# A change to a kernel

A Trainium2 kernel in Tile. Each change is traced through the code before it is run; then its result is given, and at the end why.

## The inputs

From the reference program:

~~~python
D_MODEL = 2048
BATCH = 1
SEQ = 512
DEPTH = 1
ATTN_WIDTH = D_MODEL // 2
HEAD_DIM_ATTN = 128
N_HEADS_ATTN = ATTN_WIDTH // HEAD_DIM_ATTN
DILATION_PATTERNS = ((128, 1), (512, 4), (2048, 16))
RET_WIDTH = D_MODEL // 2
N_HEADS_RET = 4
RET_V_DIM = RET_WIDTH // N_HEADS_RET
RET_QK_DIM = RET_V_DIM // 2
RET_CHUNK = 128
MIX_WIDTH = ATTN_WIDTH + RET_WIDTH
IN_SPLIT_SIZES = (ATTN_WIDTH, ATTN_WIDTH, ATTN_WIDTH, ATTN_WIDTH,
                  N_HEADS_RET * RET_QK_DIM, N_HEADS_RET * RET_QK_DIM, RET_WIDTH, RET_WIDTH)
IN_PROJ_WIDTH = sum(IN_SPLIT_SIZES)
IN_SPLIT_IDX = tuple(int(i) for i in np.cumsum(IN_SPLIT_SIZES)[:-1])
NORM_EPS = 1e-6
MASK_VALUE = -1e30
kernel_name = "hybrid_dilated_attn_retention_encoder"
_drawn_inputs = setup_inputs
def setup_inputs(seed: int = 0) -> dict:
    key = jax.random.key(seed)
    ks = jax.random.split(key, 10)
    f32 = jnp.float32
    x = jax.random.normal(ks[0], (BATCH, SEQ, D_MODEL), f32)
    c = jax.random.normal(ks[1], (BATCH, D_MODEL), f32)
    norm_gain = 1.0 + 0.02 * jax.random.normal(ks[2], (DEPTH, D_MODEL), f32)
    w_ada = 0.5 * D_MODEL ** -0.5 * jax.random.normal(ks[3], (DEPTH, D_MODEL, 3 * D_MODEL), f32)
    b_ada = 0.02 * jax.random.normal(ks[4], (DEPTH, 3 * D_MODEL), f32)
    w_in = D_MODEL ** -0.5 * jax.random.normal(ks[5], (DEPTH, D_MODEL, IN_PROJ_WIDTH), f32)
    w_out = MIX_WIDTH ** -0.5 * jax.random.normal(ks[6], (DEPTH, MIX_WIDTH, D_MODEL), f32)
    gamma = 1.0 - jnp.exp2(-5.0 - jnp.arange(N_HEADS_RET, dtype=f32))
    base_logit = jnp.log(gamma) - jnp.log1p(-gamma)
    ret_decay_logit_f = base_logit[None] + 0.1 * jax.random.normal(ks[7], (DEPTH, N_HEADS_RET), f32)
    ret_decay_logit_b = base_logit[None] + 0.1 * jax.random.normal(ks[8], (DEPTH, N_HEADS_RET), f32)
    final_gain = 1.0 + 0.02 * jax.random.normal(ks[9], (D_MODEL,), f32)
    return {"x": x, "c": c, "norm_gain": norm_gain, "w_ada": w_ada, "b_ada": b_ada,
            "w_in": w_in, "w_out": w_out, "ret_decay_logit_f": ret_decay_logit_f,
            "ret_decay_logit_b": ret_decay_logit_b, "final_gain": final_gain}
def setup_inputs(seed=0):
    import zlib
    import numpy as np
    out = dict(_drawn_inputs(seed))
    spreads = {}
    factors = {'norm_gain': 8.0, 'b_ada': 3.662, 'final_gain': 2.789}
    for name, (base, spread) in spreads.items():
        noise = np.random.default_rng([zlib.crc32(name.encode()), seed]).standard_normal(out[name].shape)
        drawn = base * np.exp(spread * noise) if base else spread * noise
        out[name] = __import__('jax').numpy.asarray(drawn.astype(out[name].dtype))
    for name, factor in factors.items():
        out[name] = (out[name] * factor).astype(out[name].dtype)
    return out
~~~

## The kernel

This version passes the check below.

~~~python
import math
from contextlib import ExitStack
import concourse.bass as bass
import concourse.tile as tile
from concourse import mybir
from concourse.masks import make_identity
from concourse._compat import with_exitstack
F32 = mybir.dt.float32
F32R = mybir.dt.float32r
I32 = mybir.dt.int32
AF = mybir.ActivationFunctionType
ALU = mybir.AluOpType
AX = mybir.AxisListType
PSUM = bass.MemoryType.PSUM
P = 128
D = 2048
S = 512
NT = S // P
NK = D // P
HD = 128
N_HEADS_A = 8
N_HEADS_R = 4
RET_V = 256
EPS = 1e-6
SLOPES = [2.0 ** (-8.0 * (h + 1.0) / N_HEADS_A) for h in range(N_HEADS_A)]
SCALE = HD ** -0.5
MASK = -1e30
TW = 2 * S - P
OFF = S - P
OFF_QA, OFF_KA, OFF_VA, OFF_ZA = 0, 1024, 2048, 3072
OFF_QR, OFF_KR, OFF_VR, OFF_ZR = 4096, 4608, 5120, 6144
UC = 256
CHUNKS = [1, 2, 2, 3, 4, 4]
N_PERSIST = 2
WARM = 7
ADA_SPAN = 0.5
TAB_SPAN = 16
WARM2 = 3
LAG = 3
RAW, WB, LOOK, LEAD, EB, YB = 3, 3, 2, 4, 1, 22
GR = 2
GATE_RATE = 0.9
N_FIRST = 13
AR = 3
@with_exitstack
def trunk_kernel(ctx, tc, x, c, norm_gain, w_ada, b_ada, w_in, w_out, dec_f, dec_b, final_gain, out):
    nc = tc.nc
    x2, o2 = x[0], out[0]
    wi, wo, wa = w_in[0], w_out[0], w_ada[0]
    const = ctx.enter_context(tc.tile_pool(name="const", bufs=1))
    wp = ctx.enter_context(tc.tile_pool(name="wp", bufs=2))
    psP = ctx.enter_context(tc.tile_pool(name="psP", bufs=4, space=PSUM))
    psA = ctx.enter_context(tc.tile_pool(name="psA", bufs=3, space=PSUM))
    psM = ctx.enter_context(tc.tile_pool(name="psM", bufs=1, space=PSUM))
    small = ctx.enter_context(tc.tile_pool(name="small", bufs=8))
    def bank(pool, nm):
        return pool.tile([P, 512], F32, tag="b", name=nm)
    turn = [0]
    def bank4(nm):
        turn[0] += 1
        return bank(psA if turn[0] % 4 else psM, nm)
    def f32(ap):
        return ap.bitcast(F32)
    def raw_tile():
        return wp.tile([P, 1024], F32, tag="raw", name="raw", bufs=RAW)
    def rsqrt_mean(dst, ss, inv_n, n):
        ms = small.tile([P, 4], F32, tag="ms", name="ms")
        nc.vector.tensor_scalar(ms[:, :n], ss, inv_n, EPS, op0=ALU.mult, op1=ALU.add)
        nc.gpsimd.tensor_tensor(dst, ms[:, :n], mhalf[:, :n], op=ALU.pow)
    def mm3(o, lh, ll, rh, rl, start, stop, swap=False):
        nc.tensor.matmul(o, lh, rh, start=start, stop=False, skip_group_check=True)
        for a, b in ((ll, rh), (lh, rl)) if swap else ((lh, rl), (ll, rh)):
            nc.tensor.matmul(o, a, b, start=False, stop=stop and b is (rl if swap else rh), skip_group_check=True)
    c_row = const.tile([NK, P], F32, name="c_row")
    nc.sync.dma_start(c_row, c.rearrange("b (k p) -> (b k) p", p=P))
    hp_scope = ExitStack()
    hp = hp_scope.enter_context(tc.tile_pool(name="hp", bufs=1, side="right"))
    hh = [hp.tile([P, S], F32R, name=f"hh{k}") for k in range(NK)]
    hl = [hp.tile([P, S], F32R, name=f"hl{k}") for k in range(NK)]
    xn_scope = ExitStack()
    xp = xn_scope.enter_context(tc.tile_pool(name="xp", bufs=1, side="right"))
    aap = xn_scope.enter_context(tc.tile_pool(name="aap", bufs=2, side="right"))
    ident = const.tile([P, P], F32, name="ident")
    make_identity(nc, ident)
    ones = const.tile([P, P], F32, name="ones")
    nc.gpsimd.memset(ones, 1.0)
    mhalf = const.tile([P, 4], F32, name="mhalf")
    nc.gpsimd.memset(mhalf, -0.5)
    mln2 = const.tile([P, 1], F32, name="mln2")
    nc.gpsimd.memset(mln2, -math.log(2.0))
    ps0 = bank(psM, "ps0")
    nc.tensor.transpose(ps0[:, 0:NK], c_row, ident[0:NK, 0:NK])
    ct = const.tile([P, NK], F32, name="ct")
    ce = const.tile([P, NK], F32, name="ce")
    nc.scalar.activation(ce, ps0[:, 0:NK], AF.Exp, scale=-1.0)
    nc.vector.tensor_scalar_add(ce, ce, 1.0)
    nc.vector.reciprocal(ce, ce)
    nc.vector.tensor_tensor(ct, ps0[:, 0:NK], ce, op=ALU.mult)
    av = const.tile([P, NK], F32, name="av")
    sv = const.tile([P, NK], F32, name="sv")
    md = const.tile([P, 2 * NK], F32, name="md")
    def ada_pieces(k0, nk):
        n = nk * P
        acc = aap.tile([P, 2, 4 * P], F32, tag="aacc", name="aacc")
        npc = max(1, 1024 // (2 * n))
        raws = {}
        def load(kr):
            raw = aap.tile([P, 1024], F32, tag="araw", name="araw", bufs=AR)
            rv = raw[:, : npc * 2 * n].rearrange("p (a b f) -> p a b f", a=npc, b=2)
            src = wa[kr * P : (kr + npc) * P, 0 : 2 * D].rearrange(
                "(a p) (b f) -> p a b f", p=P, b=2
            )[:, :, :, k0 * P : k0 * P + n]
            if npc == 1:
                nc.sync.dma_start(rv[:, 0], src[:, 0])
            else:
                for b in range(2):
                    nc.sync.dma_start(rv[:, :, b], src[:, :, b])
            raws[kr] = rv
        def add(kr):
            rv = raws[kr]
            for a in range(npc):
                if kr + a == 0:
                    nc.scalar.activation(acc[:, :, :n], rv[:, a], AF.Copy, scale=ct[:, 0:1])
                else:
                    nc.vector.scalar_tensor_tensor(
                        acc[:, :, :n], rv[:, a], ct[:, kr + a : kr + a + 1], acc[:, :, :n],
                        op0=ALU.mult, op1=ALU.add,
                    )
        def sums():
            ks = slice(k0, k0 + nk)
            for b in range(2):
                if b == 0 or nk > 2:
                    ps = bank(psM, "psm")
                    o = 0
                for j in range(nk):
                    cs = slice(o + j * P, o + (j + 1) * P)
                    nc.tensor.transpose(ps[:, cs], acc[:, b, j * P : (j + 1) * P], ident)
                for j in range(nk):
                    junk = aap.tile([P, S], F32, tag="ht", name="junk")[:, :P]
                    col = b * NK + k0 + j
                    cs = slice(o + j * P, o + (j + 1) * P)
                    nc.scalar.activation(junk, ps[:, cs], AF.Identity, accum_out=md[:, col : col + 1])
                o += nk * P
            nc.vector.tensor_tensor(sv[:, ks], md[:, ks], bg[:, ks], op=ALU.add)
            sl = slice(NK + k0, NK + k0 + nk)
            nc.vector.tensor_tensor(av[:, ks], md[:, sl], bg[:, sl], op=ALU.add)
            nc.vector.tensor_tensor(av[:, ks], av[:, ks], bg[:, 32 + k0 : 32 + k0 + nk], op=ALU.mult)
        def make_h(k):
            ps = bank(psM, "psx")
            for t in range(NT):
                nc.tensor.transpose(ps[:, t * P : (t + 1) * P], xn[t][:, k * P : (k + 1) * P], ident)
            tmp = aap.tile([P, S], F32, tag="ht", name="ht")
            nc.scalar.activation(hh[k], ps, AF.Identity, scale=av[:, k : k + 1], bias=sv[:, k : k + 1])
            if k:
                nc.scalar.activation(tmp, ps, AF.Identity, scale=av[:, k : k + 1], bias=sv[:, k : k + 1])
            else:
                nc.vector.tensor_scalar(
                    tmp, ps, av[:, k : k + 1], sv[:, k : k + 1], op0=ALU.mult, op1=ALU.add
                )
            nc.vector.tensor_tensor(hl[k], tmp, f32(hh[k]), op=ALU.subtract)
        def norm(t):
            v = xn[t][:, k0 * P : k0 * P + n]
            tc.keep_in_program_order(nc.scalar.activation(v, v, AF.Copy, scale=rsx[:, t : t + 1]))
        krs = list(range(0, NK, npc))
        def step(i):
            if i >= AR:
                add(krs[i - AR])
            if i < len(krs):
                load(krs[i])
        return (
            [(lambda i=i: step(i)) for i in range(len(krs) + AR)]
            + [(lambda t=t: norm(t)) for t in range(NT if k0 else 0)]
            + [sums]
            + [(lambda k=k: make_h(k)) for k in range(k0, k0 + nk)]
        )
    nxt = ada_pieces(0, CHUNKS[0])
    for f in nxt[: -1 - CHUNKS[0]]:
        f()
    bg_row = const.tile([48, P], F32, name="bg_row")
    nc.sync.dma_start(bg_row[0:32, :], b_ada[:, 0 : 2 * D].rearrange("b (k p) -> (b k) p", p=P))
    nc.sync.dma_start(bg_row[32:48, :], norm_gain.rearrange("b (k p) -> (b k) p", p=P))
    nc.tensor.transpose(ps0[:, 64:112], bg_row, ident[0:48, 0:48])
    bg = const.tile([P, 48], F32, name="bg")
    nc.vector.tensor_copy(bg, ps0[:, 64:112])
    nc.vector.tensor_scalar_add(bg[:, 16:32], bg[:, 16:32], 1.0)
    ssx = const.tile([P, NT, 3], F32, name="ssx")
    rsx = const.tile([P, NT], F32, name="rsx")
    xn = []
    cuts = [(0, 1024, D)] * (NT - 1) + [(0, 1024, 1536, D)]
    for t in range(NT):
        xt = xp.tile([P, D], F32, name=f"xt{t}")
        for a, b in zip(cuts[t], cuts[t][1:]):
            nc.sync.dma_start(xt[:, a:b], x2[t * P : (t + 1) * P, a:b])
        xn.append(xt)
    xk = CHUNKS[0] * P
    def warm_up(n, t):
        warm = bank(psA, "warm")
        for i in range(n):
            nc.tensor.matmul(
                warm[:, i % 4 * P : (i % 4 + 1) * P], xn[t][:, 0:P], ident,
                start=True, stop=True, skip_group_check=True,
            )
    for t in range(NT):
        for h, (a, b) in enumerate(zip(cuts[t], cuts[t][1:])):
            sq = aap.tile([P, 1024], F32, tag="araw", name="sq", bufs=AR)
            if t == NT - 1 and h == 0:
                nc.vector.tensor_tensor_reduce(
                    sq[:, : b - a], xn[t][:, a:b], xn[t][:, a:b], 1.0, 0.0, ALU.mult, ALU.add, ssx[:, t, 0:1]
                )
            else:
                nc.scalar.activation(sq[:, : b - a], xn[t][:, a:b], AF.Square, accum_out=ssx[:, t, h : h + 1])
        ms = small.tile([P, 3], F32, tag="ms2", name="ms2", bufs=2)
        nc.vector.tensor_scalar(ms[:, 0:1], ssx[:, t, 0:1], 1.0 / D, EPS, op0=ALU.mult, op1=ALU.add)
        for h in range(1, len(cuts[t]) - 1):
            nc.vector.scalar_tensor_tensor(
                ms[:, h : h + 1], ssx[:, t, h : h + 1], 1.0 / D, ms[:, h - 1 : h], op0=ALU.mult, op1=ALU.add
            )
        nc.gpsimd.tensor_tensor(rsx[:, t : t + 1], ms[:, h : h + 1], mhalf[:, 0:1], op=ALU.pow)
        nc.vector.tensor_scalar_mul(xn[t][:, :xk], xn[t][:, :xk], rsx[:, t : t + 1])
        if t == 1:
            nxt[-1 - CHUNKS[0]]()
            warm_up(WARM, 1)
    for f in nxt[-CHUNKS[0] :]:
        f()
    warm_up(WARM2, NT - 1)
    dlt = const.tile([P, TW], F32, name="dlt")
    lcn = const.tile([P, TW], F32, name="lcn")
    lg = const.tile([P, 8], F32, name="lg")
    nlg = const.tile([P, 8], F32, name="nlg")
    def table_pieces(scratch):
        V = nc.vector
        t2 = scratch[:, 0:TW]
        tf = scratch[:, TW : 2 * TW]
        ti = tf.bitcast(I32)
        def p0():
            nc.gpsimd.iota(ti, pattern=[[1, TW]], base=-OFF, channel_multiplier=-1)
            V.tensor_copy(dlt, ti)
            nc.scalar.activation(lcn, dlt, AF.Abs)
        def p1():
            V.tensor_single_scalar(t2, lcn, 256.0, op=ALU.is_le)
            V.tensor_single_scalar(lcn, lcn, 64.0, op=ALU.is_le)
        def p2():
            V.tensor_single_scalar(ti, ti, 15, op=ALU.bitwise_and)
            V.scalar_tensor_tensor(lcn, ti, 0.0, lcn, op0=ALU.is_equal, op1=ALU.add)
        def p3():
            V.tensor_single_scalar(ti, ti, 3, op=ALU.bitwise_and)
            V.scalar_tensor_tensor(t2, ti, 0.0, t2, op0=ALU.is_equal, op1=ALU.mult)
        def p4():
            V.tensor_tensor(lcn, lcn, t2, op=ALU.add)
            V.tensor_scalar(t2, lcn, 2.0, math.log(2.0), op0=ALU.is_equal, op1=ALU.mult)
        def p5():
            V.tensor_scalar(tf, lcn, 3.0, math.log(3.0), op0=ALU.is_equal, op1=ALU.mult)
            V.tensor_tensor(t2, t2, tf, op=ALU.add)
        def p6():
            V.tensor_scalar(tf, lcn, 0.0, MASK, op0=ALU.is_equal, op1=ALU.mult)
            V.tensor_tensor(lcn, t2, tf, op=ALU.add)
        def p7():
            dec = pools["w"].tile([P, 8], F32, name="dec")
            nc.sync.dma_start(dec[:, 0:4], dec_f[0:1, :].to_broadcast([P, 4]))
            nc.sync.dma_start(dec[:, 4:8], dec_b[0:1, :].to_broadcast([P, 4]))
            e8 = small.tile([P, 8], F32, tag="e8", name="e8", bufs=1)
            z8 = small.tile([P, 8], F32, tag="z8", name="z8", bufs=1)
            q8 = small.tile([P, 8], F32, tag="q8", name="q8", bufs=1)
            nc.scalar.activation(e8, dec, AF.Abs)
            nc.scalar.activation(e8, e8, AF.Exp, scale=-1.0)
            V.tensor_scalar_add(z8, e8, 2.0)
            V.reciprocal(z8, z8)
            V.tensor_tensor(z8, z8, e8, op=ALU.mult)
            V.tensor_tensor(q8, z8, z8, op=ALU.mult)
            V.memset(lg, 1.0 / 19.0)
            for n in range(17, 0, -2):
                V.tensor_tensor(lg, lg, q8, op=ALU.mult)
                V.tensor_scalar_add(lg, lg, 1.0 / n)
            V.tensor_tensor(lg, lg, z8, op=ALU.mult)
            V.tensor_single_scalar(e8, dec, 0.0, op=ALU.min)
            V.scalar_tensor_tensor(lg, lg, -2.0, e8, op0=ALU.mult, op1=ALU.add)
            V.tensor_scalar_mul(nlg, lg, -1.0)
        return [p0, p1, p2, p3, p4, p5, p6, p7]
    yp = ctx.enter_context(tc.tile_pool(name="yp", bufs=YB))
    ytiles = [None] * NK
    def y_new(k):
        ytiles[k] = yp.tile([P, S], F32, tag="y", name=f"y{k}")
        return ytiles[k]
    queue = []
    pending = []
    hold_queue = False
    def conv(src, n):
        hi = wp.tile([P, 512], F32R, tag="whi", name="whi", bufs=WB)
        lo = wp.tile([P, 512], F32R, tag="wlo", name="wlo", bufs=WB)
        dh, dl = hi[:, :n], lo[:, :n]
        if len(src.shape) == 3:
            dh = dh.rearrange("p (k f) -> p k f", k=src.shape[1])
            dl = dl.rearrange("p (k f) -> p k f", k=src.shape[1])
        nc.scalar.copy(dh, src)
        nc.vector.tensor_tensor(dl, src, f32(dh), op=ALU.subtract)
        return hi, lo
    def shared_conv(c0s, k0, nk):
        m = len(c0s)
        lo_c = min(c0s)
        st = {}
        def ld():
            if "raw" not in st:
                raw = raw_tile()
                rv = raw[:, : nk * m * UC].rearrange("p (k f) -> p k f", k=nk)
                nc.sync.dma_start(
                    rv,
                    wi[k0 * P : (k0 + nk) * P, lo_c : lo_c + m * UC].rearrange("(k p) f -> p k f", p=P),
                )
                st["raw"] = rv
        def cv(j):
            off = (c0s[j] - lo_c) // UC
            if nk == 1:
                if off // 2 not in st:
                    a, b = off // 2 * 512, min(off // 2 * 512 + 512, m * UC)
                    st[off // 2] = conv(st["raw"][:, 0, a:b], b - a)
                w = st[off // 2]
                o = off % 2 * UC
                return w[0][:, o : o + UC], w[1][:, o : o + UC]
            return conv(st["raw"][:, :, off * UC : (off + 1) * UC], nk * UC)
        return [(ld, lambda j=j: cv(j)) for j in range(m)]
    def run_queue():
        while queue:
            f = queue.pop(0)
            if f is None:
                return
            f()
    loaded = []
    def feed(item):
        if item is not None:
            if item["load"]:
                item["load"]()
            loaded.append(item)
        if len(loaded) > (LEAD if item is not None else 0):
            it = loaded.pop(0)
            pending.append((it, it["conv"]()))
        if len(pending) > (LOOK if item is not None else 0):
            flush_one()
    def flush_one():
        item, wt = pending.pop(0)
        item["mm"](wt)
        if not hold_queue:
            run_queue()
    def flush():
        while loaded or pending:
            feed(None)
    def unit_items(mode, c0, k0, nk, pss, start, stop, post, cvf=None):
        items = []
        hold = {}
        ks = list(range(k0, k0 + nk))
        for a in range(0, nk, 2):
            kk = ks[a : a + 2]
            def ld(a=a):
                m = min(4, nk - a)
                raw = raw_tile()
                nc.sync.dma_start(
                    raw[:, : m * UC].rearrange("p (k f) -> p k f", k=m),
                    wi[(k0 + a) * P : (k0 + a + m) * P, c0 : c0 + UC].rearrange(
                        "(k p) f -> p k f", p=P
                    ),
                )
                hold["raw", a] = raw
            def cv(a=a, kk=kk):
                return conv(hold["raw", a // 4 * 4][:, (a % 4) * UC : (a % 4 + len(kk)) * UC], len(kk) * UC)
            def mm(wt, kk=kk, last=(a + 2 >= nk)):
                if "ps" not in hold:
                    hold["ps"] = pss()
                ps = hold["ps"]
                wh = wt[0].rearrange("p (k f) -> p k f", f=UC)
                wl = wt[1].rearrange("p (k f) -> p k f", f=UC)
                if mode == "T":
                    for ft in range(2):
                        fs = slice(ft * P, (ft + 1) * P)
                        for j, k in enumerate(kk):
                            mm3(
                                ps[ft], wh[:, j, fs], wl[:, j, fs], hh[k], hl[k],
                                start and k == k0, stop and k == k0 + nk - 1, k == 0,
                            )
                else:
                    for t in range(NT):
                        o = ps[t // 2][:, (t % 2) * UC : (t % 2 + 1) * UC]
                        ts = slice(t * P, (t + 1) * P)
                        for j, k in enumerate(kk):
                            mm3(
                                o, hh[k][:, ts], hl[k][:, ts], wh[:, j, :], wl[:, j, :],
                                start and k == k0 and t % 2 == 0, stop and k == k0 + nk - 1,
                            )
                if last:
                    post(ps)
            items.append({"load": cvf[0] if cvf else ld if a % 4 == 0 else None, "conv": cvf[1] if cvf else cv, "mm": mm})
        return items
    pools = {}
    cur = {}
    def split(hi, lo, src, scale=1.0):
        nc.scalar.activation(hi, src, AF.Copy, scale=scale)
        if scale == 1.0:
            nc.vector.tensor_tensor(lo, src, f32(hi), op=ALU.subtract)
        else:
            nc.vector.scalar_tensor_tensor(lo, src, scale, f32(hi), op0=ALU.mult, op1=ALU.subtract)
    def ev_split(key, scale, g):
        def ev(srcs):
            for i in range(2):
                h = pools["w"].tile([P, 512], F32R, tag=f"{key}h{i}", name=f"{key}h{i}", bufs=1)
                l = pools["w"].tile([P, 512], F32R, tag=f"{key}l{i}", name=f"{key}l{i}", bufs=1)
                split(h, l, srcs[i], scale)
                cur[f"{key}h{i}", g], cur[f"{key}l{i}", g] = h, l
        return ev
    spare = {}
    def ev_v(g, alt=False):
        def ev(srcs):
            if alt:
                if "v" not in spare:
                    spare["v"] = [yp.tile([P, 512], F32R, tag="y", name=f"vx{i}") for i in range(4)]
                h, l = spare["v"][:2], spare["v"][2:]
            else:
                h = [pools["w"].tile([P, 512], F32R, tag=f"vh{i}", name=f"vh{i}", bufs=1) for i in range(2)]
                l = [pools["w"].tile([P, 512], F32R, tag=f"vl{i}", name=f"vl{i}", bufs=1) for i in range(2)]
            for i in range(2):
                split(h[i], l[i], srcs[i])
            cur["vh", g], cur["vl", g] = h, l
        return ev
    def vpart(v, j, es=slice(0, UC)):
        return v[j // 2][:, j % 2 * UC : (j % 2 + 1) * UC][:, es]
    def ev_z(g, alt=False):
        def ev(srcs):
            if alt and "g" not in spare:
                spare["g"] = [yp.tile([P, 512], F32, tag="y", name=f"gx{i}") for i in range(2)]
            for i in range(2):
                if alt:
                    s = spare["g"][i]
                else:
                    s = pools["w"].tile([P, 512], F32, tag=f"g{i}", name=f"g{i}", bufs=1)
                e = pools["w"].tile([P, 512], F32, tag="e", name="e", bufs=EB)
                nc.scalar.activation(s, srcs[i], AF.Exp, bias=mln2)
                nc.scalar.activation(e, srcs[i], AF.Abs)
                nc.scalar.activation(e, e, AF.Tanh, scale=0.5)
                nc.vector.scalar_tensor_tensor(s, s, 0.5, srcs[i], op0=ALU.min, op1=ALU.mult)
                nc.vector.scalar_tensor_tensor(s, e, 1.0, s, op0=ALU.add, op1=ALU.mult)
                cur[f"g{i}", g] = s
        return ev
    def pair_units(g):
        return {
            "q": ("T", OFF_QA + g * UC, ev_split("q", SCALE, g)),
            "k": ("T", OFF_KA + g * UC, ev_split("k", 1.0, g)),
            "v": ("N", OFF_VA + g * UC, ev_v(g)),
            "z": ("T", OFF_ZA + g * UC, ev_z(g)),
        }
    def attention(hd, i2):
        st = {}
        def begin():
            for n in ("qh", "ql", "kh", "kl", "g"):
                st[n] = cur[f"{n}{i2}", hd // 2]
            st["vh"], st["vl"] = cur["vh", hd // 2], cur["vl", hd // 2]
            wk = pools["w"]
            ad = wk.tile([P, TW], F32, tag="tab", name="ad", bufs=1)
            nc.scalar.activation(ad, dlt, AF.Abs, scale=SLOPES[hd])
            nc.vector.tensor_tensor(ad, lcn, ad, op=ALU.subtract)
            st["ad"] = ad
            st["pth"] = wk.tile([P, NT, S], F32R, tag="pth", name="pth", bufs=1)
            st["ptl"] = wk.tile([P, NT, S], F32R, tag="ptl", name="ptl", bufs=1)
        def scores(tiles):
            wk = pools["w"]
            pts = []
            for i in tiles:
                qs = slice(i * P, (i + 1) * P)
                sp = bank4("sp")
                mm3(sp, st["qh"][:, qs], st["ql"][:, qs], st["kh"], st["kl"], True, True)
                pt = wk.tile([P, S], F32, tag="p", name="pt", bufs=2)
                nm = small.tile([P, 1], F32, tag="nm", name="nm")
                den = small.tile([P, 1], F32, tag="den", name="den")
                nc.vector.tensor_tensor_reduce(
                    pt, sp, st["ad"][:, OFF - P * i : OFF - P * i + S], -1.0, 3.0e38, ALU.add, ALU.min, nm
                )
                nc.scalar.activation(pt, pt, AF.Exp, scale=-1.0, bias=nm, accum_out=den)
                pts.append((pt, den))
            for pt, den in pts:
                nc.vector.reciprocal(den, den)
                nc.vector.tensor_scalar_mul(pt, pt, den)
            st["p"] = list(zip(tiles, pts))
        def trans():
            for i, (pt, den) in st["p"]:
                qs = slice(i * P, (i + 1) * P)
                tp_ = bank4("tp")
                for j in range(NT):
                    nc.tensor.transpose(tp_[:, j * P : (j + 1) * P], pt[:, j * P : (j + 1) * P], ident)
                tv = tp_.rearrange("p (j t) -> p j t", j=NT)
                nc.scalar.copy(st["pth"][:, :, qs], tv)
                nc.vector.tensor_tensor(
                    st["ptl"][:, :, qs], tv, f32(st["pth"][:, :, qs]), op=ALU.subtract
                )
        def pv():
            op = bank4("op")
            es = slice(i2 * P, (i2 + 1) * P)
            for j in range(NT):
                mm3(
                    op, vpart(st["vh"], j, es), vpart(st["vl"], j, es),
                    st["pth"][:, j, :], st["ptl"][:, j, :], j == 0, j == NT - 1,
                )
            nc.vector.tensor_tensor(y_new(hd), op, st["g"], op=ALU.mult)
        return [
            begin, lambda: scores((0, 1)), None, None, trans, lambda: scores((2, 3)), None, None,
            trans, None, None, pv, None,
        ]
    def retention(r, i2, part="all"):
        st = {}
        def begin():
            for n in ("qh", "ql", "kh", "kl"):
                st[n] = cur[f"{n}{i2}", 10 + r // 2]
            st["vh"], st["vl"] = cur["vh", 20 + r], cur["vl", 20 + r]
            wk = pools["w"]
            dt = wk.tile([P, TW], F32, tag="tab", name="dt", bufs=1)
            nc.vector.tensor_scalar_mul(dt, dlt, lg[:, r : r + 1])
            nc.vector.scalar_tensor_tensor(
                dt, dlt, nlg[:, 4 + r : 5 + r], dt, op0=ALU.mult, op1=ALU.min
            )
            nc.scalar.activation(dt, dt, AF.Exp)
            nc.vector.scalar_tensor_tensor(dt, dlt, 0.0, dt, op0=ALU.is_equal, op1=ALU.add)
            st["dt"] = dt
            st["pth"] = wk.tile([P, NT, S], F32R, tag="pth", name="pth", bufs=1)
            st["ptl"] = wk.tile([P, NT, S], F32R, tag="ptl", name="ptl", bufs=1)
            st["ss"] = small.tile([P, 4], F32, tag="ss", name="ss")
            st["ops"] = []
        def scores(tiles):
            wk = pools["w"]
            for j in tiles:
                js = slice(j * P, (j + 1) * P)
                sp = bank4("sp")
                mm3(sp, st["kh"][:, js], st["kl"][:, js], st["qh"], st["ql"], True, True)
                pt = wk.tile([P, S], F32, tag="p", name="pt", bufs=2)
                nc.vector.tensor_tensor(pt, sp, st["dt"][:, OFF - P * j : OFF - P * j + S], op=ALU.mult)
                nc.scalar.copy(st["pth"][:, j, :], pt)
                nc.vector.tensor_tensor(st["ptl"][:, j, :], pt, f32(st["pth"][:, j, :]), op=ALU.subtract)
        def pv(b):
            op = bank4("op")
            st["ops"].append(op)
            for i in (2 * b, 2 * b + 1):
                o = op[:, (i % 2) * RET_V : (i % 2 + 1) * RET_V]
                ts = slice(i * P, (i + 1) * P)
                for j in range(NT):
                    mm3(
                        o, st["pth"][:, j, ts], st["ptl"][:, j, ts], vpart(st["vh"], j), vpart(st["vl"], j),
                        j == 0 and i % 2 == 0, j == NT - 1,
                    )
            for i in (2 * b, 2 * b + 1):
                o = op[:, (i % 2) * RET_V : (i % 2 + 1) * RET_V]
                sc = pools["w"].tile([P, RET_V], F32, tag="yn", name="sc", bufs=2)
                nc.scalar.activation(sc, o, AF.Square, accum_out=st["ss"][:, i : i + 1])
            if b == 1:
                st["rs"] = small.tile([P, 4], F32, tag="rs", name="rs")
                rsqrt_mean(st["rs"], st["ss"], 1.0 / RET_V, 4)
        def fin():
            tps = [bank4("tp") for _ in range(2)]
            for i in range(NT):
                o = st["ops"][i // 2][:, (i % 2) * RET_V : (i % 2 + 1) * RET_V]
                gsrc = cur[f"g{i // 2}", 20 + r][:, (i % 2) * RET_V : (i % 2 + 1) * RET_V]
                yn = pools["w"].tile([P, RET_V], F32, tag="yn", name="yn", bufs=2)
                nc.vector.scalar_tensor_tensor(
                    yn, o, st["rs"][:, i : i + 1], gsrc, op0=ALU.mult, op1=ALU.mult
                )
                for f in range(2):
                    nc.tensor.transpose(
                        tps[f][:, i * P : (i + 1) * P], yn[:, f * P : (f + 1) * P], ident
                    )
            for f in range(2):
                y = y_new(8 + 2 * r + f)
                if f:
                    nc.scalar.copy(y, tps[f])
                else:
                    nc.vector.tensor_copy(y, tps[f])
        first = [
            begin, lambda: scores((0, 1)), None, lambda: scores((2, 3)), None, None,
            lambda: pv(0), None, lambda: pv(1), None,
        ]
        return first, [fin, None]
    def heads(g):
        return attention(2 * g, 0) + attention(2 * g + 1, 1)
    pu = [pair_units(g) for g in range(4)]
    ph1 = [pu[g][n] for g in range(4) for n in "qkvz"][:N_FIRST]
    NU = len(ph1)
    persist = [[bank(psP, "pp") for _ in range(2)] for u in range(N_PERSIST)]
    accs = {}
    begun = set()
    keep_now = {}
    GROUPS = [[0], [1]] + [list(range(i, NU, 4)) for i in (2, 3, 4, 5)]
    ORDER = [u for g in GROUPS for u in g]
    for u in range(N_PERSIST, NU):
        accs[u] = [yp.tile([P, 512], F32, tag="y", name=f"acc{u}_{i}") for i in range(2)]
    wk_scope = ExitStack()
    k0 = 0
    agenda = {}
    fed = 0
    def plan(fs, start, span):
        for i, f in enumerate(fs):
            agenda.setdefault(start + (i * span) // len(fs), []).append(f)
    def open_wk():
        xn_scope.close()
        pools["w"] = wk_scope.enter_context(tc.tile_pool(name="wk", bufs=1))
        tabs = pools["w"].tile([P, NT * S], F32, tag="pth", name="tabs", bufs=1)
        plan(table_pieces(tabs), fed + 1, TAB_SPAN)
    def feed_next(item):
        nonlocal fed
        feed(item)
        fed += 1
        for f in agenda.pop(fed - 1, ()):
            f()
    for ci, nk in enumerate(CHUNKS):
        lastc = ci == len(CHUNKS) - 1
        items = []
        order = ORDER
        if (len(CHUNKS) - 1 - ci) % 2:
            order = order[::-1]
        if lastc:
            order = list(range(NU))
        cvs = {}
        if nk <= 2:
            for g in GROUPS:
                per = 4 // nk
                for i in range(0, len(g), per):
                    part = g[i : i + per]
                    for u, f in zip(part, shared_conv([ph1[u][1] for u in part], k0, nk)):
                        cvs[u] = f
        loose = [u for u in order if u >= N_PERSIST]
        kept, keep_now = keep_now, {} if lastc else {loose[-1]: None}
        for u in order:
            mode, c0, ev = ph1[u]
            def post(ps, u=u, ev=ev, lastc=lastc, keep_now=keep_now):
                if u in keep_now:
                    keep_now[u] = ps
                    return
                if u >= N_PERSIST:
                    for i in range(2):
                        if u not in begun:
                            nc.scalar.copy(accs[u][i], ps[i])
                        else:
                            nc.vector.tensor_tensor(accs[u][i], accs[u][i], ps[i], op=ALU.add)
                    begun.add(u)
                if lastc:
                    src = accs[u] if u >= N_PERSIST else ps
                    if u < 4:
                        ev(src)
                    else:
                        queue.append(lambda: ev(src))
                    if u % 4 == 3:
                        queue.extend(heads(u // 4))
            if u < N_PERSIST:
                pss = lambda u=u: persist[u]
                start, stop = ci == 0, lastc
            elif u in kept:
                pss = lambda u=u, kept=kept: kept[u]
                start, stop = False, u not in keep_now
            else:
                pss = lambda: [bank(psA, "pw") for _ in range(2)]
                start, stop = True, u not in keep_now
            items += unit_items(mode, c0, k0, nk, pss, start, stop, post, cvs.get(u))
        if not lastc:
            n2 = CHUNKS[ci + 1]
            nxt = []
            for i in range(0, n2, 4):
                nxt += ada_pieces(k0 + nk + i, min(4, n2 - i))
            before_last = ci == len(CHUNKS) - 2
            span = int(len(items) * ADA_SPAN) if before_last else len(items)
            plan(nxt, fed + LAG, span)
            if before_last:
                agenda.setdefault(fed + LAG + span, []).append(open_wk)
        for it in items:
            feed_next(it)
        k0 += nk
    def gate_pieces(h):
        st = {}
        gs = slice(2 * D + h * 512, 2 * D + (h + 1) * 512)
        def load(kr):
            raws[h * NK + kr] = pools["w"].tile([P, 512], F32, tag="graw", name="graw", bufs=GR)
            GQ.dma_start(raws[h * NK + kr], wa[kr * P : (kr + 1) * P, gs])
        def add(kr):
            raw = raws[h * NK + kr]
            if kr == 0:
                st["acc"] = pools["w"].tile([P, 512], F32, tag="gacc", name="gacc", bufs=1)
                nc.vector.tensor_scalar_mul(st["acc"], raw, ct[:, 0:1])
            else:
                nc.vector.scalar_tensor_tensor(
                    st["acc"], raw, ct[:, kr : kr + 1], st["acc"], op0=ALU.mult, op1=ALU.add
                )
        def total():
            row = pools["w"].tile([1, 512], F32, tag="grow", name="grow", bufs=1)
            nc.sync.dma_start(row, b_ada[0:1, gs])
            ps = bank4("psg")[0:1, :]
            nc.tensor.matmul(ps, ones[:, 0:1], st["acc"], start=True, stop=True)
            nc.vector.tensor_tensor(row, row, ps, op=ALU.add)
            nc.sync.dma_start(grow_d[0:1, h * 512 : (h + 1) * 512], row)
        return load, add, total
    dramp = ctx.enter_context(tc.tile_pool(name="dramp", bufs=1, space=bass.MemoryType.DRAM))
    grow_d = dramp.tile([1, D], F32, name="grow_d")
    raws = {}
    GQ = nc.sync
    gate = []
    gp = [gate_pieces(h) for h in range(4)]
    for n in range(4 * NK + GR):
        def step(n=n):
            if n >= GR:
                gp[(n - GR) // NK][1]((n - GR) % NK)
            if n < 4 * NK:
                gp[n // NK][0](n % NK)
        gate.append(step)
        if n >= GR and (n - GR) % NK == NK - 1:
            gate.extend([None, gp[(n - GR) // NK][2]])
    gcount = [0]
    n_gate = len(gate)
    def some_gate(due):
        gcount[0] += 1
        while gate and (due is None or gcount[0] * GATE_RATE >= n_gate - len(gate)):
            f = gate.pop(0)
            if f is not None:
                f()
            if due is not None:
                break
    held = []
    def whole(mode, c0, post):
        def pss():
            while len(held) > 1:
                f = queue.pop(0)
                if f is not None:
                    f()
            held.append(c0)
            return [bank(psP, "pp") for _ in range(2)]
        for it in unit_items(mode, c0, 0, NK, pss, True, True, post):
            feed_next(it)
            if c0 >= OFF_QR:
                some_gate(True)
    def run_unit(unit, after=()):
        mode, c0, ev = unit
        def post(ps):
            def evac():
                ev(ps)
                held.pop(0)
            queue.append(evac)
            queue.extend(after)
        whole(mode, c0, post)
    rest = [pu[g][n] for g in range(4) for n in "qkvz"][N_FIRST:]
    for i, u in enumerate(rest):
        run_unit(u, heads(3) if i == len(rest) - 1 else ())
    rq = [("T", OFF_QR + i * UC, ev_split("q", 1.0, 10 + i)) for i in range(2)]
    rk = [("T", OFF_KR + i * UC, ev_split("k", SCALE, 10 + i)) for i in range(2)]
    rv = [("N", OFF_VR + i * UC, ev_v(20 + i, i % 2 == 1)) for i in range(4)]
    rz = [("N", OFF_ZR + i * UC, ev_z(20 + i, i % 2 == 1)) for i in range(4)]
    ra = [retention(r, r % 2) for r in range(4)]
    run_unit(rv[0])
    run_unit(rz[0])
    run_unit(rq[0])
    run_unit(rk[0], ra[0][0] + ra[0][1])
    run_unit(rv[1])
    run_unit(rz[1], ra[1][0] + ra[1][1])
    run_unit(rv[2])
    run_unit(rq[1])
    run_unit(rk[1], ra[2][0])
    run_unit(rz[2], [None, None] + ra[2][1])
    run_unit(rv[3], ra[3][0])
    run_unit(rz[3], ra[3][1])
    def out_items(c0, n, pss, post):
        items = []
        hold = {}
        per = 1024 // n
        for k in range(0, NK, 512 // n):
            kk = list(range(k, k + 512 // n))
            def ld(kk=kk):
                raw = raw_tile()
                nc.sync.dma_start(
                    raw.rearrange("p (k f) -> p k f", k=per),
                    wo[kk[0] * P : (kk[0] + per) * P, c0 : c0 + n].rearrange("(k p) f -> p k f", p=P),
                )
                hold["raw", kk[0]] = raw
            def cv(kk=kk):
                return conv(hold["raw", kk[0] // per * per][:, (kk[0] % per) * n : (kk[0] % per) * n + 512], 512)
            def mm(wt, kk=kk):
                if "ps" not in hold:
                    hold["ps"] = pss()
                wh = wt[0].rearrange("p (k f) -> p k f", f=n)
                wl = wt[1].rearrange("p (k f) -> p k f", f=n)
                for t in range(NT):
                    ts = slice(t * P, (t + 1) * P)
                    for j, k in enumerate(kk):
                        o, st_ = hold["ps"][t]
                        mm3(
                            o, yh[k][:, ts], yl[k][:, ts], wh[:, j, :], wl[:, j, :],
                            k == 0 and st_, k == NK - 1,
                        )
                if kk[-1] == NK - 1:
                    post([o for o, _ in hold["ps"]])
            items.append({"load": ld if kk[0] % per == 0 else None, "conv": cv, "mm": mm})
        return items
    def post_g(dg, outs):
        for t in range(NT):
            queue.extend([lambda t=t: finish(t, dg * 512, 512, outs[t], dg), None])
    def ysplit(k):
        nc.scalar.copy(yh[k], ytiles[k])
        nc.vector.tensor_tensor(yl[k], ytiles[k], f32(yh[k]), op=ALU.subtract)
    some_gate(None)
    g0 = out_items(0, 512, lambda: [(bank(psP, "po"), True) for _ in range(NT)], lambda o: post_g(0, o))
    nf = LEAD + LOOK
    for n, it in enumerate(g0[:nf]):
        hold_queue = n == nf - 1
        feed(it)
    y0 = raw_tile()
    yh, yl = [y0[:, 0:S].bitcast(F32R)], [y0[:, S : 2 * S].bitcast(F32R)]
    ysplit(0)
    hp_scope.close()
    opA = ctx.enter_context(tc.tile_pool(name="opA", bufs=1, side="right"))
    for k in range(NK):
        hi = opA.tile([P, S], F32R, name=f"yh{k}")
        lo = opA.tile([P, S], F32R, name=f"yl{k}")
        if k:
            yh.append(hi)
            yl.append(lo)
        else:
            y0 = hi, lo
    mm_first = g0[0]["mm"]
    def first(wt):
        mm_first(wt)
        yh[0], yl[0] = y0
    g0[0]["mm"] = first
    for k in range(1, 3):
        ysplit(k)
    ny = 3
    hold_queue = False
    run_queue()
    while queue and nf < len(g0):
        feed(g0[nf])
        nf += 1
        ysplit(ny)
        ny += 1
    while queue:
        run_queue()
    wk_scope.close()
    opB = ctx.enter_context(tc.tile_pool(name="opB", bufs=1))
    res = []
    for t in range(NT):
        res.append(opB.tile([P, D], F32, name=f"res{t}"))
    fbc = opB.tile([P, D], F32, name="fbc")
    gbc = opB.tile([P, D], F32, name="gbc")
    ssf = opB.tile([P, NT, 5], F32, name="ssf")
    sst = opB.tile([P, NT], F32, name="sst")
    rsf = opB.tile([P, NT], F32, name="rsf")
    def columns(g):
        cs = slice(g * 512, (g + 1) * 512)
        fg = final_gain.rearrange("(a d) -> a d", a=1)
        return (
            [lambda: nc.sync.dma_start(gbc[:, cs], grow_d[0:1, cs].to_broadcast([P, 512]))]
            + [lambda t=t: nc.sync.dma_start(res[t][:, cs], x2[t * P : (t + 1) * P, cs]) for t in range(NT)]
            + [lambda: nc.sync.dma_start(fbc[:, cs], fg[0:1, cs].to_broadcast([P, 512]))]
        )
    def finish(t, c0, n, ps, slot):
        cs = slice(c0, c0 + n)
        tmp = opB.tile([P, 512], F32, tag="otmp", name="otmp", bufs=2)
        nc.vector.tensor_tensor(tmp[:, :n], ps, gbc[:, cs], op=ALU.mult)
        nc.vector.tensor_tensor(res[t][:, cs], res[t][:, cs], tmp[:, :n], op=ALU.add)
        ss = ssf[:, t, slot : slot + 1]
        if slot < 4:
            nc.scalar.activation(tmp[:, :n], res[t][:, cs], AF.Square, accum_out=ss)
        else:
            nc.vector.tensor_tensor_reduce(
                tmp[:, :n], res[t][:, cs], res[t][:, cs], 1.0, 0.0, ALU.mult, ALU.add, ss
            )
        if slot == 3:
            nc.vector.reduce_sum(sst[:, t : t + 1], ssf[:, t, 0:4], axis=AX.X)
            nc.vector.tensor_scalar(sst[:, t : t + 1], sst[:, t : t + 1], 1.0 / D, EPS, op0=ALU.mult, op1=ALU.add)
        if slot == 4:
            ms = small.tile([P, 4], F32, tag="ms", name="ms")
            nc.vector.scalar_tensor_tensor(
                ms[:, 0:1], ss, 1.0 / D, sst[:, t : t + 1], op0=ALU.mult, op1=ALU.add
            )
            nc.gpsimd.tensor_tensor(rsf[:, t : t + 1], ms[:, 0:1], mhalf[:, 0:1], op=ALU.pow)
        nc.vector.tensor_tensor(res[t][:, cs], res[t][:, cs], fbc[:, cs], op=ALU.mult)
    def store(t):
        for j in range(4):
            v = res[t][:, j * 512 : (j + 1) * 512]
            if j == 1:
                nc.scalar.activation(v, v, AF.Copy, scale=rsf[:, t : t + 1])
            else:
                nc.vector.tensor_scalar_mul(v, v, rsf[:, t : t + 1])
            (nc.scalar if j % 2 else nc.sync).dma_start(o2[t * P : (t + 1) * P, j * 512 : (j + 1) * 512], v)
    def run_items(items, side):
        done = 0
        for n, it in enumerate(items):
            feed(it)
            upto = min(len(side), (len(side) * (n + 1) + len(items) - 1) // len(items))
            for f in side[done:upto]:
                f()
            done = upto
    side = [lambda k=k: ysplit(k) for k in [*range(ny, NK), 0]] + columns(0)
    def last_load(k, i):
        if i == 0:
            raw = raw_tile()
            nc.sync.dma_start(
                raw.rearrange("p (k f) -> p k f", k=4),
                wo[k * P : (k + 4) * P, 1792:2048].rearrange("(k p) f -> p k f", p=P),
            )
            hold_ll["raw"] = raw
        raw = hold_ll["raw"]
        hi = yp.tile([P, 512], F32R, tag="y", name="lhi")
        lo = yp.tile([P, 512], F32R, tag="y", name="llo")
        nc.scalar.copy(hi, raw[:, i * 512 : (i + 1) * 512])
        nc.vector.tensor_tensor(lo, raw[:, i * 512 : (i + 1) * 512], f32(hi), op=ALU.subtract)
        keep.append((hi.rearrange("p (k f) -> p k f", k=2), lo.rearrange("p (k f) -> p k f", k=2)))
    keep = []
    hold_ll = {}
    ll = [lambda k=k, i=i: last_load(k, i) for k in range(0, NK, 4) for i in range(2)]
    sides = [side, columns(1) + columns(2), ll[:5] + columns(3), ll[5:]]
    run_items(g0[nf:], sides[0])
    for dg in (1, 2):
        own = (lambda nm: bank(psP, nm)) if dg == 2 else bank4
        run_items(
            out_items(
                dg * 512, 512, lambda own=own: [(own("po"), True) for _ in range(NT)],
                lambda o, dg=dg: post_g(dg, o),
            ),
            sides[dg],
        )
    def halves():
        b = [bank4("po") for _ in range(2)]
        return [(b[t // 2][:, (t % 2) * 256 : (t % 2 + 1) * 256], t % 2 == 0) for t in range(NT)]
    def post3(outs):
        for t in range(NT):
            queue.extend([lambda t=t: finish(t, 1536, 256, outs[t], 3), None])
    run_items(out_items(1536, 256, halves, post3), sides[3])
    flush()
    while queue:
        run_queue()
    for t in range(NT):
        ts = slice(t * P, (t + 1) * P)
        ps = bank(psP, "po")[:, :256]
        for k in range(NK):
            wh, wl = keep[k // 2]
            mm3(ps, yh[k][:, ts], yl[k][:, ts], wh[:, k % 2, :], wl[:, k % 2, :], k == 0, k == NK - 1)
        finish(t, 1792, 256, ps, 4)
        store(t)
_INS = ["x", "c", "norm_gain", "w_ada", "b_ada", "w_in", "w_out",
        "ret_decay_logit_f", "ret_decay_logit_b", "final_gain"]
def kernel(**inputs):
    import numpy as _np
    import concourse.bacc as _bacc
    import concourse.tile as _tile
    from concourse import mybir as _mybir
    from concourse.bass_utils import run_bass_kernel_spmd as _run
    nc = _bacc.Bacc("TRN2", target_bir_lowering=False, num_devices=1)
    arrays, args = {}, []
    for name in _INS:
        a = _np.ascontiguousarray(inputs[name])
        arrays[f"in_{name}_dram"] = a
        args.append(nc.dram_tensor(f"in_{name}_dram", a.shape, _mybir.dt.from_np(a.dtype), kind="ExternalInput").ap())
    args.append(nc.dram_tensor("out_0_dram", (1, S, D), F32, kind="ExternalOutput").ap())
    with _tile.TileContext(nc) as tc:
        trunk_kernel(tc, *args)
    r = _run(nc, [arrays], core_ids=[0])
    return r.results[0]["out_0_dram"]
~~~

## The check

Each version is built for the chip and then run in the instruction-level simulator with its race detector on. The run must end, and the outputs must be finite and agree with the reference within bounds. A version can fail by a data race, a semaphore race, a deadlock, NaN or inf, wrong values, a read of memory that it has not written, or a refusal by the build. The simulator fills memory that was never written with NaN and refuses most reads of bytes that still belong to an earlier tile. Tile gives a tile its slot at its first write; tiles of one tag take their slots in the order in which the code first writes them, while other ready work may be reordered; a deadlock over slots is found when the kernel is built.

## Change 1, to the kernel above

~~~diff
--- before.py
+++ after.py
@@ -37,7 +37,7 @@
 TAB_SPAN = 16
 WARM2 = 3
 LAG = 3
-RAW, WB, LOOK, LEAD, EB, YB = 3, 3, 2, 4, 1, 22
+RAW, WB, LOOK, LEAD, EB, YB = 4, 3, 2, 5, 1, 20
 GR = 2
 GATE_RATE = 0.9
 N_FIRST = 13
~~~

### Trace

1. The diff, one line of constants:
   - `RAW` 3 to 4: tag "raw" in `wp`, [P,1024] F32, 4096 bytes per partition per slot.
   - `LEAD` 4 to 5: how many items `feed` keeps loaded before converting; also `nf = LEAD + LOOK`, 6 to 7.
   - `YB` 22 to 20: tag "y" in `yp`, [P,512] F32, 2048 bytes per slot. Users are `acc{u}_{i}`, `y{k}`, `vx`, `gx`, `lhi`, `llo`.
   - `WB`, `LOOK`, `EB` are unchanged.

2. Space. `RAW` adds 1 x 4096 bytes; `YB` removes 2 x 2048 = 4096 bytes. Once `yp` is open the total is the same. Before that, `wp` is 4 KiB larger but the 40 KiB of `yp` are absent, and `xp`, `aap` and `hp` remain open when `yp` opens, so that later point bounds it. No new space fault.

3. `LEAD` in the steady state. `feed` loads item n, then `if len(loaded) > (LEAD ...)` converts the oldest. Can six loaded items need more than four raw slots? Across chunks 0 and 1 the items run 1, 0, 0, 1, 2, 6: raws for 1, 0, 0', 1' and the shared pair 2/6, five in all. The fifth DMA waits for the first raw's release. That needs only the conversion of item 1, whose raw has already been requested, and that conversion does not need the fifth load. The wait costs time but closes no cycle.

4. `LEAD` at the output projection. Before `g0`, `loaded` holds 5 and `pending` 2, seven old items. `for n, it in enumerate(g0[:nf])` with nf = 7 flushes exactly those seven, the last with `hold_queue` true at n = 6. Item 0's `mm` has not run, so the wrapper `g0[0]["mm"] = first` still comes in time. Loads occurred at k = 0, 2, 4, 6. Items 0 and 1 are converted, so raws 2, 4, 6 remain and `y0 = raw_tile()` is the fourth. It fits `RAW` = 4.

5. `YB`, the accumulators. `for u in range(N_PERSIST, NU)` runs u = 2 to 12 (`NU` = `N_FIRST` = 13): 11 units x 2 = 22 tiles of tag "y". Do all 22 live together, or does holding the last unit in PSUM save two slots?
   - `ORDER` is 0, 1, 2, 6, 10, 3, 7, 11, 4, 8, 12, 5, 9.
   - Chunk 0: (6-1-0) % 2 = 1, so reversed: 9, 5, 12, 8, 4, 11, 7, 3, 10, 6, 2, 1, 0. `loose[-1]` is 2, and `post` returns early for it. The other ten units write `nc.scalar.copy(accs[u][i], ps[i])`: 20 tiles, every slot filled.
   - Chunk 1: forward order; `kept` is {2}, `keep_now` is {9}. Unit 2 finishes in its kept banks. It is not in `begun`, so it issues `nc.scalar.copy(accs[2][i], ps[i])`: the first writes of tiles 21 and 22.

6. Can one of the first 20 be released before then? Each is accumulated in later chunks by `nc.vector.tensor_tensor(accs[u][i], accs[u][i], ps[i], op=ALU.add)` and last read by `ev(src)` under `lastc`, in chunk 5 or, from the queue, after it. `y_new`, `vx` and `gx` come later and release nothing earlier. So `accs[2]` can take slots only after chunk 5 has read another accumulator.

7. Can chunk 5 be reached while those copies wait, since other ready work may be reordered? Unit 2 holds two of the three `psA` banks until its copies read them. Unit 6, next in chunk 1, asks `[bank(psA, "pw") for _ in range(2)]`; one bank is free and the second must wait for unit 2's copy. Units 6, 10, 3 and the rest then cannot finish chunk 1, and so no accumulator reaches its last read. The cycle is: copy to `accs[2]` waits for a "y" slot; the slot waits for chunk 5's evacuation; that waits for the later matmuls; those wait for `psA` banks; the banks wait for the copy. No reordering breaks it.

8. Later "y" users, briefly. There are 16 `ytiles` plus four `vx` and two `gx`, but in retention 3 the `vx` reads in `pv` and the `gx` reads in `yn` precede `y14` and `y15`. That stretch closes on its own, and the forecast does not rest on it.

9. Ranking. The raw slots and `nf` stay consistent and space is neutral. The certain fault is 22 simultaneously live accumulators in 20 slots, met in chunk 1, before any value can go wrong. Tile's slot allocation should find this when the kernel is built, as a deadlock rather than a lack of space. The forecast is a deadlock.

Verdict before the run: it deadlocks (chance of passing: 2 in 100).

### Result

The version deadlocked.

~~~text
DeadlockException: Deadlock detected!
Tile acc2_0_270 (needed by I-676, InstTensorCopy from kernel.py::632) is waiting for a slot of tag 'y' of pool 'yp' (bufs=20); all of that tag's slots are held by acc10_0_286, acc10_1_287, acc11_0_288, acc11_1_289, acc12_0_290, acc12_1_291, acc3_0_272, acc3_1_273, acc4_0_274, acc4_1_275, acc5_0_276, acc5_1_277, acc6_0_278, acc6_1_279, acc7_0_280, acc7_1_281, acc8_0_282, acc8_1_283, acc9_0_284, acc9_1_285.
Tile pw_1305 (needed by I-1318, InstMatmult from kernel.py::71) is waiting for a slot of tag 'b' of pool 'psA' (bufs=3); all of that tag's slots are held by pw_1304, pw_546, pw_547.
Tile whi_1440 (needed by I-1442, InstTensorCopy from kernel.py::294) is waiting for a slot of tag 'whi' (without tag= or offset=, a tile's tag is its name) of pool 'wp' (bufs=3); all of that tag's slots are held by whi_1212, whi_1406, whi_1427.
Tile raw_1527 (needed by I-1528, InstDMACopy from kernel.py::355) is waiting for a slot of tag 'raw' (without tag= or offset=, a tile's tag is its name) of pool 'wp' (bufs=4); all of that tag's slots are held by raw_1351, raw_1391, raw_1425, raw_1471.
If the tiles on a line above must be live at the same time, raise bufs= for their tag or give some of them another tag.
  line 949, in kernel: with _tile.TileContext(nc) as tc:
~~~

## Trying a fix

Step 5 found it: `acc2_0_270` waits at bufs=20 behind ten other units' twenty tiles, and `pw_546`, `pw_547` block `psA`. `YB` 22 would regain the 4096 bytes that `RAW` took. `N_FIRST` = 12 instead leaves ten accumulated units, exactly twenty tiles.

~~~diff
--- before.py
+++ after.py
@@ -41,5 +41,5 @@
 GR = 2
 GATE_RATE = 0.9
-N_FIRST = 13
+N_FIRST = 12
 AR = 3
 @with_exitstack
~~~

Units 2 to 11 need twenty accumulators, so every first write finds a slot. Unit 12 moves into `rest`, where `run_unit` evacuates it from `psP` after `heads(2)`; `held` limits those banks to two units. Chunk ends remain 2 and 9, so the kept banks still match. Space is unchanged. The remaining risk is a second slot cycle from `LEAD` 5, or from `vx` and `gx` in twenty slots; the code order appears to close both. Chance of passing: 86 in 100.

The patched version passed the check.

The run confirms that twenty accumulators fit twenty slots, with `RAW`, `LEAD` and `YB` as the change set them; the patched version was not run on a chip. The patch cures the fault for the check and adds no order for its own sake. It gives up unit 12's early accumulation: that unit now waits for `rest`. Setting `YB` to 22 beside the deeper prefetch is the other place; that, and its space, is untested.

## Why change 1 failed

The rule is in the code and in the message: tiles of one tag that are live together need as many slots. Before the change, 11 accumulated units, two tiles each, matched `YB` = 22 exactly, with none to spare. Holding one unit in `psA` for a chunk delays its first write but saves no slot, since every accumulator lives until the last chunk.

On a chip. The build stops while the instructions are being ordered, so no program exists and nothing reaches a chip.

The trace in hindsight. Steps 5 and 6 decided it, and both hold. Step 7 is right that the wait closes through the three `psA` banks, but false in saying that unit 6 needs two banks at once and that units 6, 10, 3 and the rest cannot finish chunk 1. Each `ps[i]` is added into its own accumulator and released alone, so one free bank serves the other units half by half. By a count of the tile numbers, `pw_1304` and `pw_1305` belong to unit 2 again, in chunk 2, where it is once more held back: the first half stays for chunk 3, whose add needs `acc2_0`, and the second half finds no bank.

Step 3's raw count recounts to five against four slots, and the "raw" line of the message fits the stall behind "whi", not a separate cycle. The build had stopped before steps 4 and 8 could be tested. The patched version keeps all three constants of the change and passes, which bears out what steps 2, 3, 4 and 8 expected of space, raw slots, `nf` and the later "y" users. The trace named no second fault, and none showed.

To carry over. When a change lowers a tag's `bufs`, count the tiles that live across loop passes and find the pass in which the last is first written; a unit held back in PSUM for one pass only postpones its slots.
